# A change to a kernel

A Trainium2 kernel in Tile for eight cores. Each change is traced through the code before it is run; then its result is given, and at the end why.

## The inputs

From the reference program:

~~~python
D_MODEL = 1024
BATCH = 1
SEQ = 1024
DEPTH = 1
CHUNK = 64
EPS = 1e-6
CONV_CH = D_MODEL
CONV_WIDTH = 31
SGU_CH = D_MODEL
SGU_GROUPS = 8
SGU_GROUP_CH = SGU_CH // SGU_GROUPS
SGU_BLOCK = 128
IN_WIDTH = 2 * CONV_CH + 2 * SGU_CH + 2 * D_MODEL
PEER_HEADS = 8
PEER_N_KEYS = 128
PEER_N_EXPERTS = PEER_N_KEYS * PEER_N_KEYS
PEER_TOPK = 16
PEER_D_KEY = 256
PEER_D_HALF = PEER_D_KEY // 2
PEER_TOKEN_BLOCK = 128
kernel_name = "hybrid_conv_sgu_peer_adaln_block"
_drawn_inputs = setup_float32
def setup_float32(seed: int = 0) -> dict:
    key = jax.random.key(0)
    ks = jax.random.split(key, 24)
    f32 = jnp.float32
    L, D = DEPTH, D_MODEL
    def nrm(k, shape, scale):
        return jax.random.normal(k, shape, f32) * scale
    return {
        "x": nrm(ks[0], (BATCH, SEQ, D), 1.0),
        "c": nrm(ks[1], (BATCH, D), 1.0),
        "w_ada": nrm(ks[2], (L, D, 6 * D), 0.5 * D ** -0.5),
        "b_ada": nrm(ks[3], (L, 6 * D), 0.01),
        "g_norm1": 1.0 + nrm(ks[4], (L, D), 0.02),
        "w_in": nrm(ks[5], (L, D, IN_WIDTH), D ** -0.5),
        "conv_dw_w": nrm(ks[6], (L, CONV_WIDTH, CONV_CH), CONV_WIDTH ** -0.5),
        "conv_dw_b": nrm(ks[7], (L, CONV_CH), 0.01),
        "conv_ln_g": 1.0 + nrm(ks[8], (L, CONV_CH), 0.02),
        "conv_ln_b": nrm(ks[9], (L, CONV_CH), 0.01),
        "w_conv_out": nrm(ks[10], (L, CONV_CH, D), CONV_CH ** -0.5),
        "sgu_ln_g": 1.0 + nrm(ks[11], (L, SGU_CH), 0.02),
        "sgu_ln_b": nrm(ks[12], (L, SGU_CH), 0.01),
        "w_spatial": nrm(ks[13], (L, SGU_GROUPS, SGU_BLOCK, SGU_BLOCK), SGU_BLOCK ** -0.5),
        "b_spatial": 1.0 + nrm(ks[14], (L, SGU_GROUPS, SGU_BLOCK), 0.02),
        "w_sgu_out": nrm(ks[15], (L, SGU_CH, D), SGU_CH ** -0.5),
        "w_out": nrm(ks[16], (L, D, D), D ** -0.5),
        "g_norm2": 1.0 + nrm(ks[17], (L, D), 0.02),
        "w_query": nrm(ks[18], (L, D, PEER_HEADS * PEER_D_KEY), D ** -0.5),
        "sub_keys": nrm(ks[19], (L, PEER_HEADS, 2, PEER_N_KEYS, PEER_D_HALF), PEER_D_HALF ** -0.5),
        "expert_u": nrm(ks[20], (L, PEER_N_EXPERTS, D), D ** -0.5),
        "expert_v": nrm(ks[21], (L, PEER_N_EXPERTS, D), 1.0),
        "g_final": 1.0 + nrm(ks[22], (D,), 0.02),
    }
def setup_float32(seed=0):
    import zlib
    import numpy as np
    out = dict(_drawn_inputs(seed))
    spreads = {}
    factors = {'g_norm1': 3.98,
     'conv_dw_b': 64.0,
     'conv_ln_g': 200.0,
     'conv_ln_b': 200.0,
     'sgu_ln_g': 99.017,
     'sgu_ln_b': 200.0,
     'b_spatial': 85.835,
     'g_final': 22.046,
     'g_norm2': 46.895}
    for name, (base, spread) in spreads.items():
        noise = np.random.default_rng([zlib.crc32(name.encode()), seed]).standard_normal(out[name].shape)
        drawn = base * np.exp(spread * noise) if base else spread * noise
        out[name] = jnp.asarray(drawn.astype(out[name].dtype))
    for name, factor in factors.items():
        out[name] = (out[name] * factor).astype(out[name].dtype)
    return out
def setup_inputs():
    return {k: jnp.asarray(v).astype(jnp.bfloat16) for k, v in setup_float32(0).items()}
~~~

## The kernel

This version passes the check below. Parts that the changes do not touch are left out, as marked.

~~~python
from concourse import mybir
import concourse.bass as bass
from concourse.masks import make_identity
from concourse.kernels.custom_comms.mesh import tile_mesh_einops_device
BF = mybir.dt.bfloat16
F32 = mybir.dt.float32
U32 = mybir.dt.uint32
ALU = mybir.AluOpType
ACT = mybir.ActivationFunctionType
AX = mybir.AxisListType
EIGHT = ("core_a", "core_b", "hbm")
GROUPS = [list(range(8))]
EPS = 1e-6
DVE_TAPS = 19
ND = 96
NS = 32
STEPS = 32
PT = 32
GT = 7
GS = 9
SPANS = ((0, 32, 0), (32, 32, 32), (64, 16, 96), (80, 16, 0), (96, 32, 64))
def input_shard_spec():
    return {
        "w_ada": (None, None, EIGHT),
        "b_ada": (None, EIGHT),
        "conv_dw_w": (None, None, EIGHT),
        "conv_dw_b": (None, EIGHT),
    }
def kernel(tc, ins, outs):
    nc = tc.nc
    V, S, T = nc.vector, nc.scalar, nc.tensor
    pid = nc.sync.partition_id()
    def a2a(out, in_, pattern):
        tile_mesh_einops_device(tc, out, in_, rearrange=pattern, replica_groups=GROUPS)
    def gather(out, in_, pattern):
        tile_mesh_einops_device(tc, out, in_, repeat=pattern, replica_groups=GROUPS)
    with tc.sbuf_pool(name="sb", bufs=1) as pool, tc.psum_pool(name="ps", bufs=1) as pp, \
            tc.manual_schedule(engines={mybir.EngineType.PE, mybir.EngineType.SP, mybir.EngineType.DVE, mybir.EngineType.Activation, mybir.EngineType.Pool}):
        def t2(shape, dtype=BF, name="t2"):
            return pool.tile(shape, dtype, name=name, tag="t2k", bufs=8)
        def t4(shape, dtype=F32, name="t4"):
            return pool.tile(shape, dtype, name=name, tag="t4k", bufs=4)
        def mm(shape, dtype=F32, name="mm"):
            return pp.tile(shape, dtype, name=name, tag="mm", bufs=6)
        def sm(shape, dtype=F32, name="sm"):
            return pp.tile(shape, dtype, name=name, tag="sm", bufs=2)
        def keep(shape, dtype, name):
            return pool.tile(shape, dtype, name=name)
# ... lines 49 to 60 left out
        def rsqrt(out, in_, scale=1.0):
            n, f = out.shape
            V.tensor_scalar(out=out, in0=in_, scalar1=scale, scalar2=EPS, op0=ALU.mult, op1=ALU.add)
            nc.gpsimd.tensor_tensor(out=out, in0=out, in1=mhalf[0:n, 0:f], op=ALU.pow)
# ... lines 65 to 67 left out
        DEP = mybir.DependencyInfo(mybir.DependencyClass.Sync, mybir.DependencyReason.DATA)
        def load(out, in_, after=None):
            d = nc.sync.dma_start(out=out, in_=in_)
            if after is not None:
                tc.add_manual_dep(d.ins, after.ins.name, DEP, reason="keep the exchange's path free")
            if len(issued) >= 4:
                tc.add_manual_dep(d.ins, issued[-4].ins.name, DEP, reason="pace the loads")
            issued.append(d)
        def rows(eng, tile_, dst, ap, n):
            eng.dma_start(out=tile_[dst:dst + n, :], in_=ap.rearrange("o (r c) -> (o r) c", c=128))
        rows(nc.sync, cr, 0, ins["c"][:, :], 8)
        rows(S, cr, 8, ins["b_ada"][:, :], 6)
        rows(S, cr, 14, ins["g_norm1"][:, :], 8)
        xt = pool.tile([128, 8, 1024], BF, name="xt", tag="s16a")
        for i in range(4):
            nc.sync.dma_start(out=xt[:, i, :], in_=ins["x"][0, i * 128:(i + 1) * 128, :])
        wada = pool.tile([128, 8, 768], BF, name="wada", tag="wada")
        wav = ins["w_ada"][0].rearrange("(k p) c -> p k c", p=128)
        for q in range(4):
            nc.sync.dma_start(out=wada[:, 2 * q:2 * q + 2, :], in_=wav[:, 2 * q:2 * q + 2, :])
        win = pool.tile([128, 6, 8, 128], BF, name="win", tag="gr0")
        wiv = ins["w_in"][0].rearrange("(k p) (s g c) -> p s k g c", p=128, s=6, g=8)
        def load_win(s_, eng_load):
            eng_load(win[:, s_], wiv[:, s_, :, bass.ds(pid, 1), :].rearrange("p k o c -> p k (o c)"))
        for s_ in (1, 0):
            load_win(s_, lambda o, i: nc.sync.dma_start(out=o, in_=i))
        nc.sync.dma_start(out=vr[0:31, :], in_=ins["conv_dw_w"][0])
        rows(nc.sync, vr, 31, ins["conv_dw_b"][:, :], 1)
        rows(nc.sync, vr, 32, ins["conv_ln_g"][:, :], 8)
        rows(nc.sync, vr, 40, ins["conv_ln_b"][:, :], 8)
        rows(nc.sync, vr, 48, ins["g_norm2"][:, :], 8)
        nc.sync.dma_start(out=vr[56:64, :], in_=ins["g_final"].rearrange("(r c) -> r c", c=128))
        UT = pool.tile([128, 8, 2048], BF, name="UT", tag="s32u")
        sgu = pool.tile([128, 6, 1024], BF, name="sgu", tag="s32q")
        wsr, gB, bB, bsB, xo, dr_ = (sgu[:, i, :] for i in range(6))
        wsr = wsr.rearrange("p (g j) -> p g j", g=8)
        dr = dr_.rearrange("p (g j) -> p g j", g=8)
        cps = sm([128, 22], BF, name="cps")
        T.transpose(cps[:], cr[0:22, :], ident[0:22, 0:22])
        vc = keep([128, 22], F32, "vc")
        V.tensor_copy(vc[:], cps[:])
        th = keep([128, 8], F32, "thc")
        S.activation(out=th[:], in_=vc[:, 0:8], func=ACT.Tanh, scale=0.5)
        cs = keep([128, 8], F32, "cs")
        V.scalar_tensor_tensor(out=cs[:], in0=th[:], scalar=1.0, in1=vc[:, 0:8], op0=ALU.add, op1=ALU.mult)
        c2 = keep([128, 8, 2], BF, "c2")
        V.tensor_scalar(out=c2[:, :, 0], in0=cs[:], scalar1=0.5, scalar2=None, op0=ALU.mult)
        V.scalar_tensor_tensor(out=c2[:, :, 1], in0=cs[:], scalar=0.5, in1=c2[:, :, 0], op0=ALU.mult, op1=ALU.subtract)
        ssq = keep([128, 8], F32, "ssq")
        rr = keep([128, 8], F32, "rr")
        def stats(hf):
            for i in range(4 * hf, 4 * hf + 4):
                junk = UT[:, i, 0:1024]
                if i % 2 == 0:
                    S.activation(out=junk, in_=xt[:, i, :], func=ACT.Square, accum_out=ssq[:, i:i + 1])
                else:
                    V.scalar_tensor_tensor(out=junk, in0=xt[:, i, :], scalar=1.0, in1=xt[:, i, :],
                                           op0=ALU.mult, op1=ALU.mult, accum_out=ssq[:, i:i + 1])
            cl = slice(4 * hf, 4 * hf + 4)
            rsqrt(rr[:, cl], ssq[:, cl], 1.0 / 1024)
        def diag(hf):
            for i in range(4 * hf, 4 * hf + 4):
                if i % 2:
                    S.activation(out=dr[:, i, :], in_=ident[:], func=ACT.Copy, scale=rr[:, i:i + 1])
                else:
                    V.tensor_scalar(out=dr[:, i, :], in0=ident[:], scalar1=rr[:, i:i + 1], scalar2=None, op0=ALU.mult)
        nT = pool.tile([128, 8, 1024], BF, name="nT", tag="s16b")
        def xhat_mm(hf, k):
            ps = mm([128, 512], name="xps")
            for i in range(4):
                T.matmul(ps[:, i * 128:(i + 1) * 128], lhsT=xt[:, 4 * hf + i, k * 128:(k + 1) * 128],
                         rhs=dr[:, 4 * hf + i, :], start=True, stop=True)
            return ps
        def xhat_out(hf, k, ps):
            dst = nT[:, k, hf * 512:(hf + 1) * 512]
            if k % 2 == 0:
                S.activation(out=dst, in_=ps[:], func=ACT.Identity, scale=sc1[:, k:k + 1], bias=modT[:, k:k + 1])
            else:
                V.tensor_scalar(out=dst, in0=ps[:], scalar1=sc1[:, k:k + 1], scalar2=modT[:, k:k + 1],
                                op0=ALU.mult, op1=ALU.add)
        stats(0)
# ... lines 149 to 151 left out
        for g, ks in ((0, range(6)), (1, range(6, 8))):
            for j in range(6):
                for k in ks:
                    T.matmul(mps[:, g, j, :], lhsT=wada[:, k, j * 128:(j + 1) * 128], rhs=c2[:, k, :],
                             start=(k == ks[0]), stop=(k == ks[-1]))
        modl = keep([128, 6], F32, "modl")
        V.tensor_reduce(out=modl[:], in_=mps[:].rearrange("p g j h -> p j g h"), axis=AX.XY, op=ALU.add)
        modb = keep([128, 6], F32, "modb")
        V.tensor_tensor(out=modb[:], in0=modl[:], in1=vc[:, 8:14], op=ALU.add)
# ... lines 161 to 173 left out
        uring = pool.tile([128, 6, 1024], BF, name="uring", tag="wada")
        uraw = []
        euv = ins["expert_u"].rearrange("o (r i p) d -> (o r) i p d", r=8, p=128)
        def load_u(n):
            for i in range(len(uraw), min(len(uraw) + n, done_u[0] + 6, 16)):
                u_ = uring[:, i % 6, :]
                load(u_, euv[bass.ds(pid, 1), i].rearrange("o p d -> (o p) d"))
                uraw.append(u_)
        done_u = [0]
        def u_transposes(n, pick=lambda i: True):
            for i in range(done_u[0], min(done_u[0] + n, 16)):
                load_u(i + 1 - len(uraw) if i >= len(uraw) else 0)
                ps = sm([128, 8, 128], BF, name="ups")
                for k in range(8):
                    T.transpose(ps[:, k, :], uraw[i][:, k * 128:(k + 1) * 128], ident[:])
                if pick(i):
                    S.activation(out=UT[:, :, i * 128:(i + 1) * 128], in_=ps[:], func=ACT.Copy)
                else:
                    V.tensor_copy(UT[:, :, i * 128:(i + 1) * 128], ps[:])
                done_u[0] += 1
                load_u(1)
        load_u(6)
        wcs = pool.tile([128, 2, 8, 1024], BF, name="wcs", tag="s32w")
# ... lines 197 to 201 left out
        V.scalar_tensor_tensor(out=sc1[:], in0=modT[:, 8:16], scalar=1.0, in1=vc[:, 14:22], op0=ALU.add, op1=ALU.mult)
# ... lines 203 to 206 left out
        def pT(s_, hf):
            ps = mm([128, 512], name="pps")
            for k in range(8):
                T.matmul(ps[:], lhsT=win[:, s_, k, :], rhs=nT[:, k, hf * 512:(hf + 1) * 512], start=(k == 0), stop=(k == 7))
            return ps
        def zhalf(hf):
            pg = pT(1, hf)
            tg = t2([128, 512], F32, name="tg")
            S.activation(out=tg[:], in_=pg[:], func=ACT.Tanh, scale=0.5)
            pv = pT(0, hf)
            V.scalar_tensor_tensor(out=zp[:, 30 + hf * 512:30 + (hf + 1) * 512], in0=tg[:], scalar=1.0, in1=pv[:],
                                   op0=ALU.add, op1=ALU.mult)
        acc = t4([128, 1024], F32, name="acc")
        first = 31 - DVE_TAPS
        def dve_taps(pairs):
            for hf, k in pairs:
                ah = acc[:, hf * 512:(hf + 1) * 512]
                src = zp[:, k + hf * 512:k + hf * 512 + 512]
                if k == first:
                    V.tensor_scalar(out=ah, in0=src, scalar1=dwh[:, k:k + 1], scalar2=dwb, op0=ALU.mult, op1=ALU.add)
                else:
                    V.scalar_tensor_tensor(out=ah, in0=src, scalar=dwh[:, k:k + 1], in1=ah, op0=ALU.mult, op1=ALU.add)
        for k in range(6):
# ... lines 230 to 233 left out
        T.transpose(vps[:], vr[0:64, :], ident[0:64, 0:64])
        vt = keep([128, 64], F32, "vt")
        V.tensor_copy(vt[:], vps[:])
        dwh = keep([128, 31], F32, "dwh")
        V.tensor_scalar(out=dwh[:], in0=vt[:, 0:31], scalar1=0.5, scalar2=None, op0=ALU.mult)
        dwb, lng, lnb, gn2, gfin = vt[:, 31:32], vt[:, 32:40], vt[:, 40:48], vt[:, 48:56], vt[:, 56:64]
        stats(1)
        diag(1)
        zhalf(0)
        for k in range(8):
            xhat_out(1, k, xhat_mm(1, k))
        V.tensor_scalar(out=g1h[:], in0=modT[:, 16:24], scalar1=0.5, scalar2=None, op0=ALU.mult)
        V.scalar_tensor_tensor(out=sc2[:], in0=modT[:, 32:40], scalar=1.0, in1=gn2, op0=ALU.add, op1=ALU.mult)
        dve_taps([(0, k) for k in range(first, first + 4)])
        zhalf(1)
        dg = keep([128, first, 128], BF, "dg")
        vs = t2([128, 8, 128], name="vs")
        for q in range(2):
            ps = mm([128, 4, 128], name="vps_")
            for i in range(4):
                for k in range(8):
                    T.matmul(ps[:, i, :], lhsT=nT[:, k, (4 * q + i) * 128:(4 * q + i + 1) * 128], rhs=win[:, 3, k, :],
                             start=(k == 0), stop=(k == 7))
            S.activation(out=vs[:, 4 * q:4 * q + 4, :], in_=ps[:], func=ACT.Copy)
            for k in range(q * first // 2, (q + 1) * first // 2):
                S.activation(out=dg[:, k, :], in_=ident[:], func=ACT.Copy, scale=dwh[:, k:k + 1])
        nc.gpsimd.memset(wsr[0:64, :, 64:128], 0.0)
        vrx = t2([128, 8, 128], name="vrx")
        a2a(vrx[:], vs[:], "R p S f -> S p R f")
        us = t2([128, 8, 128], name="us")
        for hf in range(2):
            ps = pT(2, hf)
            S.activation(out=us[:].rearrange("p a b -> p (a b)")[:, hf * 512:(hf + 1) * 512], in_=ps[:], func=ACT.Copy)
        ur = t2([128, 8, 128], name="ur")
        a2a(ur[:], us[:], "R p S f -> S p R f")
        def conv_mm(hf):
            ps = mm([128, 512], name="cps")
            for k in range(first):
                T.matmul(ps[:], lhsT=dg[:, k, :], rhs=zp[:, k + hf * 512:k + hf * 512 + 512], start=(k == 0), stop=(k == first - 1))
            return ps
        zs = t2([128, 8, 128], name="zs")
        def conv_out(hf, ps):
            V.tensor_tensor(out=zs[:].rearrange("p a b -> p (a b)")[:, hf * 512:(hf + 1) * 512], in0=ps[:],
                            in1=acc[:, hf * 512:(hf + 1) * 512], op=ALU.add)
        h0 = [(0, k) for k in range(first + 4, 31)]
        h1 = [(1, k) for k in range(first, 31)]
        both = [x for pr in zip(h0, h1) for x in pr]
        dve_taps(both[:14])
        c0 = conv_mm(0)
        vflat = vrx[:].rearrange("p a b -> p (a b)")
        st6 = keep([128, 2, 6], F32, "st6")
# ... lines 285 to 287 left out
        V.bn_aggr(out=mv[:], in_=st6[:])
        vrs = keep([128, 1], F32, "vrs")
        rsqrt(vrs[:], mv[:, 1:2])
        dve_taps(both[14:])
        conv_out(0, c0)
        vh = t2([128, 1024], name="vh")
        V.tensor_scalar(out=vh[:], in0=vflat, scalar1=mv[:, 0:1], scalar2=vrs[:], op0=ALU.subtract, op1=ALU.mult)
        V.tensor_tensor(out=vh[:], in0=vh[:], in1=gB, op=ALU.mult)
        vl = t2([128, 1024], name="vl")
        V.tensor_tensor(out=vl[:], in0=vh[:], in1=bB, op=ALU.add)
# ... lines 298 to 300 left out
        wsT = t2([128, 8, 128], name="wsT")
        S.activation(out=wsT[:], in_=wps[:], func=ACT.Copy)
        xps = sm([128, 8, 128], BF, name="xops")
        for k in range(8):
            T.transpose(xps[:, k, :], xo[:, k * 128:(k + 1) * 128], ident[:])
        xoT = t2([128, 8, 128], name="xoT")
        S.activation(out=xoT[:], in_=xps[:], func=ACT.Copy)
        c1 = conv_mm(1)
        dve_taps(h1[len(h0):])
        conv_out(1, c1)
        zr = t2([128, 8, 128], name="zr")
        gs_ = pool.tile([128, 8, 2, 128], BF, name="gs_", tag="t4k", bufs=4)
        for s_ in (4, 5):
            for hf in range(2):
                ps = pT(s_, hf)
                S.activation(out=gs_[:, 4 * hf:4 * hf + 4, s_ - 4, :], in_=ps[:].rearrange("p (a b) -> p a b", a=4),
                             func=ACT.Tanh, scale=0.5)
            if s_ == 4:
                for q in range(8):
                    load(wcs[:, 1, q:q + 1], wsv[:, q:q + 1])
                u_transposes(7)
        gr = pool.tile([128, 8, 2, 128], BF, name="gr", tag="t4k", bufs=4)
        a2a(zr[:], zs[:], "R p S f -> S p R f")
        a2a(gr[:].rearrange("p r s f -> p r (s f)"), gs_[:].rearrange("p r s f -> p r (s f)"), "R p S f -> S p R f")
        for q in range(8):
            load(wcs[:, 0, q:q + 1], wcv[:, q:q + 1])
# ... lines 327 to 338 left out
        u_transposes(3)
        zsq = S.activation(out=zq[:, 0:4, :], in_=zr[:, 0:4, :], func=ACT.Square)
        V.tensor_tensor(out=zq[:, 4:8, :], in0=zr[:, 4:8, :], in1=zr[:, 4:8, :], op=ALU.mult)
        load_u(6)
        wo = pool.tile([128, 8, 1024], BF, name="wo", tag="s16a")
# ... lines 344 to 348 left out
        wq = pool.tile([128, 8, 2048], BF, name="wq", tag="s32q")
# ... lines 350 to 358 left out
        V.scalar_tensor_tensor(out=var[:], in0=mu[:, 0:1], scalar=-1.0, in1=mu[:, 0:1], op0=ALU.mult, op1=ALU.mult)
        V.tensor_tensor(out=var[:], in0=var[:], in1=mu[:, 1:2], op=ALU.add)
        V.tensor_scalar(out=var[:], in0=var[:], scalar1=0.0, scalar2=None, op0=ALU.max)
# ... lines 362 to 364 left out
        V.tensor_scalar(out=dz[:, 0, :], in0=identf[:], scalar1=mu[:, 0:1], scalar2=rs[:], op0=ALU.mult, op1=ALU.mult)
        V.tensor_scalar(out=dz[:, 1, :], in0=identf[:], scalar1=rs[:], scalar2=None, op0=ALU.mult)
        mb = t4([128, 8, 128], F32, name="mb")
        def proj(q, w, src):
            ps = mm([128, 4, 128], name="prj")
            for i in range(4):
                for k in range(8):
                    T.matmul(ps[:, i, :], lhsT=w[:, k, (4 * q + i) * 128:(4 * q + i + 1) * 128], rhs=src[:, k, :],
                             start=(k == 0), stop=(k == 7))
            return ps
# ... lines 375 to 419 left out
        V.tensor_scalar(out=dn[:], in0=identf[:], scalar1=r2[:], scalar2=None, op0=ALU.mult)
        skT = t4([128, 16, 128], BF, name="skT")
        def sk_transposes(q):
            ps = sm([128, 8, 128], BF, name="skps")
            for i in range(8):
                T.transpose(ps[:, i, :], skr[:, 8 * q + i, :], ident[:])
            return ps
        sk0 = sk_transposes(0)
        S.activation(out=skT[:, 0:8, :], in_=sk0[:], func=ACT.Copy)
# ... lines 429 to 443 left out
        n2a = pool.tile([128, 8, 8, ND], BF, name="n2a", tag="s16b")
# ... lines 445 to 447 left out
        key = pool.tile([128, 16, 128], U32, name="key", tag="s16a")
# ... lines 449 to 463 left out
        topk = pool.tile([128, 2400], U32, name="topk", tag="gr0")
        used = [0]
        def carve(a, b, dtype):
            n = a * b
            ap = topk[:, used[0]:used[0] + n]
            used[0] += n
            if dtype != U32:
                ap = ap.bitcast(dtype)
            return ap.rearrange("p (a b) -> p a b", a=a)
# ... lines 473 to 485 left out
        Vt = pool.tile([128, 16, 1024], BF, name="Vt", tag="s32q")
# ... lines 487 to 489 left out
        ga_ = pool.tile([128, 16384], BF, name="ga_", tag="s32w")
        ga = ga_[:, 0:16 * 8 * ND].rearrange("p (i r t) -> p i r t", i=16, r=8)
        def phase_a(st):
            i, th_ = divmod(st, 2)
            ps = mm([128, 4, ND], name="aps")
            for k in range(8):
                T.matmul(ps[:], lhsT=UT[:, k, i * 128:(i + 1) * 128], rhs=n2a[:, 4 * th_:4 * th_ + 4, k, 0:ND],
                         start=(k == 0), stop=(k == 7))
            S.activation(out=ga[:, i, 4 * th_:4 * th_ + 4, :], in_=ps[:], func=ACT.Gelu_apprx_tanh)
        phase_a(0)
        scores(3, pend)
        n2r = t2([128, 8, 128], name="n2r")
        for st in range(1, GT):
            phase_a(st)
            if st in (2, 3):
                ps = mm([128, 4, 128], name="nrp")
                for i in range(4):
                    T.matmul(ps[:, i, :], lhsT=n2x[:, 4 * (st - 2) + i].rearrange("p j t -> p (j t)"), rhs=ident[:], start=True, stop=True)
                S.activation(out=n2r[:, 4 * (st - 2):4 * (st - 2) + 4, :], in_=ps[:], func=ACT.Copy)
        tvu = tv.bitcast(U32)
        ix = carve(16, 16, U32)
        V.tensor_scalar(out=ix, in0=tvu, scalar1=127, scalar2=None, op0=ALU.bitwise_and)
        val = carve(16, 16, U32)
        V.tensor_scalar(out=val, in0=tvu, scalar1=0xFFFFFF80, scalar2=None, op0=ALU.bitwise_and)
        ixh = carve(8, 16, U32)
        ixv = ix.rearrange("p (h two) j -> p h two j", two=2)
        valv = val.bitcast(F32).rearrange("p (h two) j -> p h two j", two=2)
        V.tensor_scalar(out=ixh, in0=ixv[:, :, 0, :], scalar1=7, scalar2=None, op0=ALU.logical_shift_left)
        cand = carve(8, 50, F32)
        ce = carve(8, 50, U32)
        def candidates(out, first_, second, op):
            off = 0
            for a, nb in ((0, 16), (1, 8), (2, 5), (3, 4), (4, 3)):
                V.tensor_tensor(out=out[:, :, off:off + nb], in0=first_[:, :, a:a + 1].to_broadcast([128, 8, nb]),
                                in1=second[:, :, 0:nb], op=op)
                off += nb
            for a in (5, 6, 7):
                V.tensor_tensor(out=out[:, :, off:off + 2], in0=first_[:, :, a:a + 1].to_broadcast([128, 8, 2]),
                                in1=second[:, :, 0:2], op=op)
                off += 2
            V.tensor_tensor(out=out[:, :, off:off + 8], in0=first_[:, :, 8:16],
                            in1=second[:, :, 0:1].to_broadcast([128, 8, 8]), op=op)
        candidates(cand, valv[:, :, 0, :], valv[:, :, 1, :], ALU.add)
        candidates(ce, ixh, ixv[:, :, 1, :], ALU.bitwise_or)
        m1 = keep([128, 8], F32, "m1")
        V.tensor_scalar(out=m1[:], in0=cand[:, :, 0], scalar1=1.0, scalar2=None, op0=ALU.add)
        V.tensor_tensor(out=cand, in0=cand, in1=m1[:].unsqueeze(2).to_broadcast([128, 8, 50]), op=ALU.subtract)
        V.scalar_tensor_tensor(out=ce, in0=cand.bitcast(U32), scalar=0xFFFFC000, in1=ce,
                               op0=ALU.bitwise_and, op1=ALU.bitwise_or)
# ... lines 539 to 547 left out
        d2 = carve(8, 16, U32)
        V.tensor_scalar(out=d2, in0=kvu, scalar1=0xFFFFC000, scalar2=None, op0=ALU.bitwise_and)
        e1 = carve(8, 16, U32)
        V.tensor_scalar(out=e1, in0=kvu, scalar1=0x3F80, scalar2=7, op0=ALU.bitwise_and, op1=ALU.logical_shift_right)
        e2 = carve(8, 16, U32)
        V.tensor_scalar(out=e2, in0=kvu, scalar1=127, scalar2=None, op0=ALU.bitwise_and)
        trio = keep([128, 3, 128], BF, "trio")
        V.tensor_copy(trio[:, 0, :], e1.rearrange("p h j -> p (h j)"))
        V.tensor_copy(trio[:, 1, :], e2.rearrange("p h j -> p (h j)"))
        ex = carve(8, 16, F32)
        S.activation(out=ex, in_=d2.bitcast(F32), func=ACT.Exp, bias=1.0)
        esum = keep([128, 8], F32, "esum")
        V.tensor_reduce(out=esum[:], in_=ex, axis=AX.X, op=ALU.add)
        einv = keep([128, 8], F32, "einv")
        V.reciprocal(einv[:], esum[:])
        V.tensor_tensor(out=trio[:, 2, :].rearrange("p (h j) -> p h j", h=8), in0=ex,
                        in1=einv[:].unsqueeze(2).to_broadcast([128, 8, 16]), op=ALU.mult)
        pick = t2([128, 4, 128], name="pick")
        nc.gpsimd.memset(pick[:], 0.0)
        for j in range(4):
            nc.gpsimd.tensor_copy(pick[:, j, j * NS:(j + 1) * NS], ident[:, ND:128])
        sel = keep([128, NS], BF, "sel")
        nc.gpsimd.tensor_copy(sel[:], ident[:, 0:NS])
        for j in range(1, 4):
            nc.gpsimd.tensor_tensor(out=sel[:], in0=sel[:], in1=ident[:, j * NS:(j + 1) * NS], op=ALU.add)
        iot = t2([128, 128, 8], name="iot")
        nc.gpsimd.iota(iot[:], pattern=[[1, 128], [0, 8]], base=0, channel_multiplier=0, allow_small_or_imprecise_dtypes=True)
        for st in range(GT, GS):
            phase_a(st)
        tps = sm([128, 3, 128], BF, name="tps")
        for i in range(3):
            T.transpose(tps[:, i, :], trio[:, i, :], ident[:])
        triT = keep([128, 3, 128], BF, "triT")
        sxp = mm([128, 3, STEPS], name="sxp")
        for j in range(4):
            T.matmul(sxp[:], lhsT=pick[:, j, :], rhs=trio[:].rearrange("p r (s j) -> p r s j", j=4)[:, :, :, j],
                     start=(j == 0), stop=(j == 3))
        sx = keep([128, 3, STEPS], F32, "sx")
        V.tensor_copy(sx[:], sxp[:])
        sidx = keep([128, STEPS], U32, "sidx")
        V.scalar_tensor_tensor(out=sidx[:], in0=sx[:, 0, :], scalar=128.0, in1=sx[:, 1, :], op0=ALU.mult, op1=ALU.add)
        V.tensor_copy(triT[:], tps[:])
        gt_early = pool.tile([128, 2, 8, 16, PT], BF, name="gt_early", tag="gr0")
        Gr, Gsend = [gt_early[:, 0], gt_early[:, 1], ga_[:, 16 * 8 * ND:].rearrange("p (r i t) -> p r i t", r=8, i=16)], []
        def send_g(p, dst):
            a2a(dst.rearrange("p r i t -> p r (i t)"), Gsend[p][:].rearrange("p (s i) t -> p s (i t)", s=8), "R p S f -> S p R f")
        def one_hots(ch):
            t0 = ch * 8
            oa = t2([128, 128, 8], name="oa")
            ob = t2([128, 128, 8], name="ob")
            def bc(r):
                return triT[:, r, t0:t0 + 8].unsqueeze(1).to_broadcast([128, 128, 8])
            V.tensor_tensor(out=oa[:], in0=iot[:], in1=bc(0), op=ALU.is_equal)
            V.tensor_tensor(out=ob[:], in0=iot[:], in1=bc(1), op=ALU.is_equal)
            V.tensor_tensor(out=ob[:], in0=ob[:], in1=bc(2), op=ALU.mult)
            return oa, ob
        def gate_chunk(ch, oa, ob):
            p, c0 = divmod(ch, PT // 8)
            if c0 == 0:
                Gsend.append(pool.tile([128, 128, PT], BF, name="Gs", tag="s16a" if p % 2 else "wada"))
            for q in range(2):
                ps = mm([128, 4, 128], name="gps")
                for t in range(4):
                    T.matmul(ps[:, t, :], lhsT=ob[:, :, q * 4 + t], rhs=oa[:, :, q * 4 + t], start=True, stop=True)
                l0 = c0 * 8 + q * 4
                S.activation(out=Gsend[p][:, :, l0:l0 + 4], in_=ps[:].rearrange("p t j -> p j t"), func=ACT.Copy)
            if c0 == PT // 8 - 1:
                send_g(p, Gr[p])
        def gate_mult(p, i):
            t0, n, _ = SPANS[p]
            V.tensor_tensor(out=ga[:, i, :, t0:t0 + n], in0=ga[:, i, :, t0:t0 + n],
                            in1=Gr[t0 // PT][:, :, i, t0 % PT:t0 % PT + n], op=ALU.mult)
        def fetch(dst, table, st):
            nc.gpsimd.indirect_dma_start(out=dst, out_offset=None, in_=ins[table][0],
                                         in_offset=bass.IndirectOffsetOnAxis(ap=sidx[:, st:st + 1], axis=0))
        urows, nxt = {}, [0, 0, 0]
        dots = keep([128, STEPS], F32, "dots")
        hs = keep([128, STEPS], F32, "hs")
        hsel = keep([128, STEPS, NS], BF, "hsel")
        def fetch_u(n):
            for st in range(nxt[0], min(nxt[0] + n, STEPS)):
                if st % 2 == 0:
                    t_ = t4([128, 2, 1024], BF, name="urow")
                    urows[st], urows[st + 1] = t_[:, 0], t_[:, 1]
                fetch(urows[st], "expert_u", st)
                nxt[0] += 1
        def dot(n):
            for st in range(nxt[1], min(nxt[1] + n, STEPS)):
                r_ = urows.pop(st)
                V.tensor_tensor(out=r_, in0=r_, in1=n2r[:].rearrange("p k c -> p (k c)"), op=ALU.mult)
                S.activation(out=r_, in_=r_, func=ACT.Copy, accum_out=dots[:, st:st + 1])
                nxt[1] += 1
                if st % 4 == 3:
                    g = slice(st - 3, st + 1)
                    S.activation(out=hs[:, g], in_=dots[:, g], func=ACT.Gelu_apprx_tanh)
                    V.tensor_tensor(out=hs[:, g], in0=hs[:, g], in1=sx[:, 2, g], op=ALU.mult)
                    V.tensor_tensor(out=hsel[:, g, :], in0=sel[:].unsqueeze(1).to_broadcast([128, 4, NS]),
                                    in1=hs[:, g].unsqueeze(2).to_broadcast([128, 4, NS]), op=ALU.mult)
                if st % 2:
                    fetch_u(2)
        def vslot(st):
            return vslots[st % 18]
        def fetch_v(n):
            for st in range(nxt[2], min(nxt[2] + n, STEPS)):
                fetch(vslot(st), "expert_v", st)
                nxt[2] += 1
        NCH = ND // 8
        fetch_u(8)
        oh = {}
        for ch in range(2):
            oh[ch] = one_hots(ch)
        vslots = []
        chunk_at = {GS + 2 + ch * 20 // 12: ch for ch in range(NCH)}
        mults = list(range(16))
        for st in range(GS, 32):
            phase_a(st)
            if st in chunk_at:
                ch = chunk_at[st]
                gate_chunk(ch, *oh.pop(ch))
                if ch + 2 < NCH:
                    oh[ch + 2] = one_hots(ch + 2)
                if ch == 2 * PT // 8 - 1:
                    vbuf = pool.tile([128, 8, 1024], BF, name="vbuf", tag="s16a")
                    vslots += [vbuf[:, i, :] for i in range(8)]
            if st >= GS + 2 and st % 5:
                dot(1)
            if st > 24:
                fetch_v(1)
            if st > 19:
                while mults and mults[0] <= st // 2 - 2 and len(mults) > 2 * (31 - st):
                    gate_mult(0, mults.pop(0))
        for i in mults:
            gate_mult(0, i)
        post = pool.tile([128, 16384], BF, name="post", tag="s32u")
        vslots += [post[:, 6144 + i * 1024:7168 + i * 1024] for i in range(10)]
        yx = sm([128, 8, NS], name="yx")
        def sparse_v(c):
            if c == 0:
                T.matmul(yx[:], lhsT=zero[:], rhs=Vt[:, 0, 0:8 * NS], start=True, stop=False, skip_group_check=True)
            for st in range(4 * c, 4 * c + 4):
                for k in range(8):
                    T.matmul(yx[:, k, :], lhsT=vslot(st)[:, k * 128:(k + 1) * 128], rhs=hsel[:, st, :],
                             start=False, stop=(st == STEPS - 1), skip_group_check=True)
        fin_state = {}
        fin_all = pool.tile([128, 1024], BF, name="fin_all")
        fa_all = pool.tile([128, 8, 1024], BF, name="fa_all", tag="s16b")
        def ysend(p, k0, nk):
            t0, n, _ = SPANS[p]
            o = t0 * 64 + k0 * 8 * n
            return post[:, o:o + nk * 8 * n].rearrange("p (s k t) -> p s k t", s=8, k=nk)
        def residual(p, src, ks):
            t0, n, _ = SPANS[p]
            nk = ks.stop - ks.start
            bc = [128, nk, n]
            if p not in fin_state:
                fin_state[p] = (pool.tile([128, 8, PT], BF, name="hg", bufs=2)[:, :, 0:n], pool.tile([128, 8, PT], BF, name="fq", bufs=2)[:, :, 0:n])
            hg, fq = fin_state[p]
            xs = t2([128, 512], F32, name="xs")[:, 0:nk * n].rearrange("p (k t) -> p k t", k=nk)
            if src is None:
                yr = t4([128, 2048], BF, name="yr")[:, 0:8 * nk * n].rearrange("p (r k t) -> p r k t", r=8, k=nk)
                a2a(yr.rearrange("p r k t -> p r (k t)"), ysend(p, ks.start, nk).rearrange("p s k t -> p s (k t)"), "R p S f -> S p R f")
                V.tensor_reduce(out=xs, in_=yr.rearrange("p r k t -> p k t r"), axis=AX.X, op=ALU.add)
                src = xs
            V.tensor_tensor(out=xs, in0=src, in1=modT[:, 40 + ks.start:40 + ks.stop].unsqueeze(2).to_broadcast(bc), op=ALU.mult)
            V.tensor_tensor(out=xs, in0=xs, in1=hT[:, ks, t0:t0 + n], op=ALU.add)
            S.activation(out=fq[:, ks, :], in_=xs, func=ACT.Square)
            V.tensor_tensor(out=hg[:, ks, :], in0=xs, in1=gfin[:, ks].unsqueeze(2).to_broadcast(bc), op=ALU.mult)
        def norm(p):
            hg, fq = fin_state[p]
            n = SPANS[p][1]
            fps = mm([n, 1], name="fps")
            for k in range(8):
                T.matmul(fps[:], lhsT=fq[:, k, :], rhs=ones[:, 0:1], start=(k == 0), stop=(k == 7))
            fs = pool.tile([PT, 1], F32, name="fs", bufs=2)[0:n]
            V.tensor_copy(fs, fps[:])
            fr = pool.tile([PT, 1], F32, name="fr", bufs=2)[0:n]
            rsqrt(fr, fs)
            ops_ = sm([n, 8, 128], BF, name="ops_")
            for k in range(8):
                T.transpose(ops_[:, k, :], hg[:, k, :], ident[:])
            fin_state[p] = (ops_, fr)
        def finish(p):
            ops_, fr = fin_state[p]
            t0, n, base = SPANS[p]
            fin, fa = fin_all[base:base + n], fa_all[base:base + n]
            V.tensor_scalar(out=fin[:, 0:640], in0=ops_[:, 0:5, :].rearrange("p k d -> p (k d)"), scalar1=fr, scalar2=None, op0=ALU.mult)
            S.activation(out=fin[:, 640:1024], in_=ops_[:, 5:8, :].rearrange("p k d -> p (k d)"), func=ACT.Copy, scale=fr)
            gather(fa, fin, "R p f -> S p R f")
            nc.sync.dma_start(out=outs[0][0].rearrange("(r t) d -> t r d", r=8)[t0:t0 + n], in_=fa)
        def v_step(p, k):
            t0, n, _ = SPANS[p]
            last = p == 3
            ps = mm([128, 8, n], name="yps")
            for i in range(16):
                T.matmul(ps[:], lhsT=Vt[:, i, k * 128:(k + 1) * 128], rhs=ga[:, i, :, t0:t0 + n], start=(i == 0), stop=(i == 15))
            nk = 4 if last else 8
            k0 = k // nk * nk
            S.activation(out=ysend(p, k0, nk)[:, :, k - k0, :], in_=ps[:], func=ACT.Copy)
            if p < 3:
                gate_mult(p + 1, 2 * k)
                gate_mult(p + 1, 2 * k + 1)
            if k == k0 + nk - 1:
                residual(p, None, slice(k0, k0 + nk))
        def chunk(c):
            sparse_v(c)
            if c < 4:
                fetch_v(4)
        for k in range(8):
            v_step(0, k)
            dot(2 if k < 4 else 1)
            if k < 5:
                fetch_v(2)
            if k == 6:
                chunk(0)
        for k in range(8):
            v_step(1, k)
            if k < 4:
                dot(2)
            if k == 2:
                norm(0)
            if k == 3:
                finish(0)
            if k % 2:
                chunk(1 + k // 2)
        for k in range(8):
            v_step(2, k)
            if k == 4:
                norm(1)
            if k == 5:
                finish(1)
            if k in (1, 4, 6):
                chunk(5 + (1, 4, 6).index(k))
        residual(4, yx[:], slice(0, 8))
        for k in range(8):
            v_step(3, k)
            if k == 2:
                norm(4)
                finish(4)
            if k == 5:
                norm(2)
                finish(2)
        norm(3)
        finish(3)
~~~

## The check

Each version is built for the chip and then run in the instruction-level simulator with its race detector on. The run must end, and the outputs must be finite and agree with the reference within bounds. A version can fail by a data race, a semaphore race, a deadlock, NaN or inf, wrong values, a read of memory that it has not written, or a refusal by the build. The simulator fills memory that was never written with NaN and refuses most reads of bytes that still belong to an earlier tile. Tile gives a tile its slot at its first write; tiles of one tag take their slots in the order in which the code first writes them, while other ready work may be reordered; a deadlock over slots is found when the kernel is built.

## Change 1, to the kernel above

~~~diff
--- before.py
+++ after.py
@@ -15,10 +15,10 @@
 ND = 96
 NS = 32
 STEPS = 32
-PT = 32
+PT = 48
 GT = 7
-GS = 9
-SPANS = ((0, 32, 0), (32, 32, 32), (64, 16, 96), (80, 16, 0), (96, 32, 64))
+GS = 10
+SPANS = ((0, 32, 0), (32, 48, 64), (80, 16, 0), (96, 32, 32))
 def input_shard_spec():
     return {
         "w_ada": (None, None, EIGHT),
@@ -98,7 +98,7 @@
         rows(nc.sync, vr, 48, ins["g_norm2"][:, :], 8)
         nc.sync.dma_start(out=vr[56:64, :], in_=ins["g_final"].rearrange("(r c) -> r c", c=128))
         UT = pool.tile([128, 8, 2048], BF, name="UT", tag="s32u")
-        sgu = pool.tile([128, 6, 1024], BF, name="sgu", tag="s32q")
+        sgu = pool.tile([128, 8, 1024], BF, name="sgu", tag="s32q")
         wsr, gB, bB, bsB, xo, dr_ = (sgu[:, i, :] for i in range(6))
         wsr = wsr.rearrange("p (g j) -> p g j", g=8)
         dr = dr_.rearrange("p (g j) -> p g j", g=8)
@@ -246,7 +246,7 @@
         V.scalar_tensor_tensor(out=sc2[:], in0=modT[:, 32:40], scalar=1.0, in1=gn2, op0=ALU.add, op1=ALU.mult)
         dve_taps([(0, k) for k in range(first, first + 4)])
         zhalf(1)
-        dg = keep([128, first, 128], BF, "dg")
+        dg = sgu[:, 6:8, :].rearrange("p a b -> p (a b)")[:, 0:first * 128].rearrange("p (k c) -> p k c", k=first)
         vs = t2([128, 8, 128], name="vs")
         for q in range(2):
             ps = mm([128, 4, 128], name="vps_")
@@ -587,8 +587,12 @@
         sidx = keep([128, STEPS], U32, "sidx")
         V.scalar_tensor_tensor(out=sidx[:], in0=sx[:, 0, :], scalar=128.0, in1=sx[:, 1, :], op0=ALU.mult, op1=ALU.add)
         V.tensor_copy(triT[:], tps[:])
-        gt_early = pool.tile([128, 2, 8, 16, PT], BF, name="gt_early", tag="gr0")
-        Gr, Gsend = [gt_early[:, 0], gt_early[:, 1], ga_[:, 16 * 8 * ND:].rearrange("p (r i t) -> p r i t", r=8, i=16)], []
+        gt_early = pool.tile([128, 8192], BF, name="gt_early", tag="gr0")
+        chunk_span = [p for p in range(3) for _ in range(SPANS[p][1] // 8)]
+        def gate_view(ap, p):
+            return ap.rearrange("p (r i t) -> p r i t", r=8, i=16)
+        Gr = [gate_view(ga_[:, 16 * 8 * ND:], 0), gate_view(gt_early[:, 0:6144], 1), gate_view(gt_early[:, 6144:], 2)]
+        Gsend = []
         def send_g(p, dst):
             a2a(dst.rearrange("p r i t -> p r (i t)"), Gsend[p][:].rearrange("p (s i) t -> p s (i t)", s=8), "R p S f -> S p R f")
         def one_hots(ch):
@@ -602,21 +606,23 @@
             V.tensor_tensor(out=ob[:], in0=ob[:], in1=bc(2), op=ALU.mult)
             return oa, ob
         def gate_chunk(ch, oa, ob):
-            p, c0 = divmod(ch, PT // 8)
+            p = chunk_span[ch]
+            t0, n, _ = SPANS[p]
+            c0 = ch - t0 // 8
             if c0 == 0:
-                Gsend.append(pool.tile([128, 128, PT], BF, name="Gs", tag="s16a" if p % 2 else "wada"))
+                Gsend.append(pool.tile([128, 128, n], BF, name="Gs", tag=("s16a", "wada", "t4k")[p], bufs=(1, 1, 4)[p]))
             for q in range(2):
                 ps = mm([128, 4, 128], name="gps")
                 for t in range(4):
                     T.matmul(ps[:, t, :], lhsT=ob[:, :, q * 4 + t], rhs=oa[:, :, q * 4 + t], start=True, stop=True)
                 l0 = c0 * 8 + q * 4
                 S.activation(out=Gsend[p][:, :, l0:l0 + 4], in_=ps[:].rearrange("p t j -> p j t"), func=ACT.Copy)
-            if c0 == PT // 8 - 1:
+            if c0 == n // 8 - 1:
                 send_g(p, Gr[p])
         def gate_mult(p, i):
             t0, n, _ = SPANS[p]
             V.tensor_tensor(out=ga[:, i, :, t0:t0 + n], in0=ga[:, i, :, t0:t0 + n],
-                            in1=Gr[t0 // PT][:, :, i, t0 % PT:t0 % PT + n], op=ALU.mult)
+                            in1=Gr[p][:, :, i, :], op=ALU.mult)
         def fetch(dst, table, st):
             nc.gpsimd.indirect_dma_start(out=dst, out_offset=None, in_=ins[table][0],
                                          in_offset=bass.IndirectOffsetOnAxis(ap=sidx[:, st:st + 1], axis=0))
@@ -631,22 +637,32 @@
                     urows[st], urows[st + 1] = t_[:, 0], t_[:, 1]
                 fetch(urows[st], "expert_u", st)
                 nxt[0] += 1
-        def dot(n):
+        hdone = [0]
+        def dot(n, by_dve=False):
             for st in range(nxt[1], min(nxt[1] + n, STEPS)):
                 r_ = urows.pop(st)
-                V.tensor_tensor(out=r_, in0=r_, in1=n2r[:].rearrange("p k c -> p (k c)"), op=ALU.mult)
-                S.activation(out=r_, in_=r_, func=ACT.Copy, accum_out=dots[:, st:st + 1])
+                if by_dve:
+                    V.scalar_tensor_tensor(out=r_, in0=r_, scalar=1.0, in1=n2r[:].rearrange("p k c -> p (k c)"),
+                                           op0=ALU.mult, op1=ALU.mult, accum_out=dots[:, st:st + 1])
+                else:
+                    V.tensor_tensor(out=r_, in0=r_, in1=n2r[:].rearrange("p k c -> p (k c)"), op=ALU.mult)
+                    S.activation(out=r_, in_=r_, func=ACT.Copy, accum_out=dots[:, st:st + 1])
                 nxt[1] += 1
-                if st % 4 == 3:
-                    g = slice(st - 3, st + 1)
-                    S.activation(out=hs[:, g], in_=dots[:, g], func=ACT.Gelu_apprx_tanh)
-                    V.tensor_tensor(out=hs[:, g], in0=hs[:, g], in1=sx[:, 2, g], op=ALU.mult)
-                    V.tensor_tensor(out=hsel[:, g, :], in0=sel[:].unsqueeze(1).to_broadcast([128, 4, NS]),
-                                    in1=hs[:, g].unsqueeze(2).to_broadcast([128, 4, NS]), op=ALU.mult)
                 if st % 2:
                     fetch_u(2)
+                if st % 4 == 1:
+                    weigh(st // 4)
+        def weigh(groups):
+            if groups > hdone[0]:
+                g = slice(4 * hdone[0], 4 * groups)
+                n = g.stop - g.start
+                hdone[0] = groups
+                S.activation(out=hs[:, g], in_=dots[:, g], func=ACT.Gelu_apprx_tanh)
+                V.tensor_tensor(out=hs[:, g], in0=hs[:, g], in1=sx[:, 2, g], op=ALU.mult)
+                V.tensor_tensor(out=hsel[:, g, :], in0=sel[:].unsqueeze(1).to_broadcast([128, n, NS]),
+                                in1=hs[:, g].unsqueeze(2).to_broadcast([128, n, NS]), op=ALU.mult)
         def vslot(st):
-            return vslots[st % 18]
+            return vslots[st % 24]
         def fetch_v(n):
             for st in range(nxt[2], min(nxt[2] + n, STEPS)):
                 fetch(vslot(st), "expert_v", st)
@@ -666,12 +682,15 @@
                 gate_chunk(ch, *oh.pop(ch))
                 if ch + 2 < NCH:
                     oh[ch + 2] = one_hots(ch + 2)
-                if ch == 2 * PT // 8 - 1:
+                if ch == 3:
                     vbuf = pool.tile([128, 8, 1024], BF, name="vbuf", tag="s16a")
                     vslots += [vbuf[:, i, :] for i in range(8)]
-            if st >= GS + 2 and st % 5:
-                dot(1)
-            if st > 24:
+                if ch == 9:
+                    vbuf2 = pool.tile([128, 6, 1024], BF, name="vbuf2", tag="wada")
+                    vslots += [vbuf2[:, i, :] for i in range(6)]
+            if st >= GS + 2 and st % 7:
+                dot(1, st % 3 == 0)
+            if (19 < st < 28) or st > 29:
                 fetch_v(1)
             if st > 19:
                 while mults and mults[0] <= st // 2 - 2 and len(mults) > 2 * (31 - st):
@@ -734,57 +753,45 @@
             S.activation(out=fin[:, 640:1024], in_=ops_[:, 5:8, :].rearrange("p k d -> p (k d)"), func=ACT.Copy, scale=fr)
             gather(fa, fin, "R p f -> S p R f")
             nc.sync.dma_start(out=outs[0][0].rearrange("(r t) d -> t r d", r=8)[t0:t0 + n], in_=fa)
-        def v_step(p, k):
+        def v_step(p, k, nk):
             t0, n, _ = SPANS[p]
-            last = p == 3
             ps = mm([128, 8, n], name="yps")
             for i in range(16):
                 T.matmul(ps[:], lhsT=Vt[:, i, k * 128:(k + 1) * 128], rhs=ga[:, i, :, t0:t0 + n], start=(i == 0), stop=(i == 15))
-            nk = 4 if last else 8
-            k0 = k // nk * nk
-            S.activation(out=ysend(p, k0, nk)[:, :, k - k0, :], in_=ps[:], func=ACT.Copy)
-            if p < 3:
+            S.activation(out=ysend(p, k // nk * nk, nk)[:, :, k % nk, :], in_=ps[:], func=ACT.Copy)
+            if p < 2:
                 gate_mult(p + 1, 2 * k)
                 gate_mult(p + 1, 2 * k + 1)
-            if k == k0 + nk - 1:
-                residual(p, None, slice(k0, k0 + nk))
-        def chunk(c):
-            sparse_v(c)
-            if c < 4:
-                fetch_v(4)
         for k in range(8):
-            v_step(0, k)
-            dot(2 if k < 4 else 1)
-            if k < 5:
-                fetch_v(2)
+            v_step(0, k, 8)
+            dot(2 if k % 4 < 3 else 1, k % 2 == 0)
+            fetch_v(1)
+            if k in (5, 7):
+                sparse_v((k - 5) // 2)
+        weigh(STEPS // 4)
+        for k in range(8):
+            v_step(1, k, 4)
+            if k == 0:
+                residual(0, None, slice(0, 8))
+            if k in (1, 2, 4, 5, 6, 7):
+                sparse_v((1, 2, 4, 5, 6, 7).index(k) + 2)
+            fetch_v((3, 3, 3, 3, 2, 2, 2, 2)[k])
+            if k == 3:
+                norm(0)
+                residual(1, None, slice(0, 4))
+            if k == 4:
+                finish(0)
+        residual(1, None, slice(4, 8))
+        residual(3, yx[:], slice(0, 8))
+        for k in range(8):
+            v_step(2, k, 4)
+            if k == 3:
+                norm(3)
+                finish(3)
+                residual(2, None, slice(0, 4))
             if k == 6:
-                chunk(0)
-        for k in range(8):
-            v_step(1, k)
-            if k < 4:
-                dot(2)
-            if k == 2:
-                norm(0)
-            if k == 3:
-                finish(0)
-            if k % 2:
-                chunk(1 + k // 2)
-        for k in range(8):
-            v_step(2, k)
-            if k == 4:
                 norm(1)
-            if k == 5:
                 finish(1)
-            if k in (1, 4, 6):
-                chunk(5 + (1, 4, 6).index(k))
-        residual(4, yx[:], slice(0, 8))
-        for k in range(8):
-            v_step(3, k)
-            if k == 2:
-                norm(4)
-                finish(4)
-            if k == 5:
-                norm(2)
-                finish(2)
-        norm(3)
-        finish(3)
+        residual(2, None, slice(4, 8))
+        norm(2)
+        finish(2)
~~~

### Trace

1. The hunks in order.
 - Constants: PT 48, GS 10, four spans with output bases 0, 64, 0, 32.
 - `sgu` grows to 8 rows on tag s32q, and `dg` becomes a view of rows 6 and 7.
 - `gt_early` is flat (gr0), and `Gr` is three views.
 - `Gsend` tiles use tags s16a, wada, t4k.
 - `dot` gains a DVE form, `weigh` is split out, `vslot` goes modulo 24.
 - The loop adds `vbuf2` (wada) and new dot and fetch conditions.
 - The tail is rewritten: `v_step(p, k, nk)`, and `residual`, `norm`, `finish`, `sparse_v` are called at new places.

2. Does `dg` fit and survive? 12*128 = 1536 elements of 2048 in two rows. `sgu` is 16 KiB, and `wq` on the same tag is 32 KiB, so the slot does not grow. The last reader of `dg` is `conv_mm(1)`, written before `wq` is created. Closed by that order.

3. Do the gate views match? `ga_` has 16384 - 12288 = 4096 = 8*16*32 elements. `gt_early[0:6144]` = 8*16*48, and `6144:8192` = 8*16*16. `chunk_span` is 0 four times, 1 six times, 2 twice, and `c0` runs 0..3, 0..5, 0..1. Each index lands inside its tile.

4. Do output and PSUM shapes hold at n = 48? `yps` takes 8*48*4 = 1536 B, within a 2 KiB bank. `ops_` takes 2048 B on 48 partitions. `fin_all[64:112]` starts at a quadrant. `ysend` for span 1 covers 2048..5120, span 2 covers 5120..6144, and the `post` V slots begin at 6144. `yr` needs at most 2048 elements. These close.

5. Are V slots made before use? `chunk_at` maps 12, 13, 15, 17, 18, 20, 22, 23, 25, 27, 28, 30 to chunks 0..11. `vbuf` comes at st 17; fetches 0..7 run at st 20..27. `vbuf2` comes at st 27 after the send of `Gsend[1]`; fetches 8 and 9 run at st 30 and 31 in its rows. Span 0 of the tail adds 8 (18), and the next phase reaches 21, 24, 27, 30, 32. Fetch 24 reuses slot 0, last read in `sparse_v(0)` at k = 5 of the first phase. No early reuse.

6. Can the third send buffer get a t4k slot? Its tag has 4 slots, shared with `urow`. `fetch_u(8)` first fills all four with pairs 0..3. Each odd `dot` is followed by `fetch_u(2)`, so a freed slot is claimed for the next pair at once. Dots run when `st >= 12` and `st % 7`: st 12, 13 (2), 15..20 (6), 22..27 (6), giving 14 by the end of st 27. Seven pairs are consumed, seven more are fetched: pairs 7, 8, 9, 10 hold all four slots.

7. At st 28 chunk 10 has p = 2 and `c0` = 0, so a tile on t4k is created and first written by `S.activation(out=Gsend[p][...])`. It is the twelfth tile after pairs 0..10 in that sequence. No dot is written in st 28, since 28 % 7 is 0. A slot comes free only when pair 7 is finished by dots 14 and 15, written at st 29 and 30.

8. Can dots 14 and 15 run first? At st 29, 29 % 3 is 2, so dot 14 takes the ACT form: `S.activation(out=r_, in_=r_, func=ACT.Copy, accum_out=...)`. That ACT instruction is written after the blocked one. `tc.manual_schedule(engines={...})` names PE, SP, DVE, Activation and Pool, so ACT issues in written order; the Trainium skill states that ScalarE's queue is strict FIFO. Pairs 8, 9 and 10 are finished later still. Dot 15 is the DVE form, but pair 7 also needs dot 14. The cycle is: `Gsend[2]` write waits for pair 7's release, which waits for dot 14's ACT read, which stands behind that write. A scheduler free to lift dot 14 ahead would escape it, but the listed engines speak against that.

9. Were other t4k holders possibly free? `acc`, `gs_`, `gr`, `mb` and `skT` only take slots earlier; they add none. `bufs` stays 4. The cycle stands.

10. Do all dots exist? The loop gives 14 + 3 (st 29, 30, 31) = 17. The first tail phase gives 2, 2, 2, 1, 2, 2, 2, 1 = 14. The total is 31, and no later call to `dot` remains; the removed phase-1 `dot(2)` calls used to finish the count. So dot 31 is never issued and `dots[:, 31]` is never written.

11. Who reads it? At dot 29 `weigh(7)` covers columns 0..27. Then `weigh(STEPS // 4)` takes `g = slice(28, 32)` and `S.activation(out=hs[:, g], in_=dots[:, g], ...)` reads column 31. `dots` is a `keep` tile with no memset in the printed lines. That is a second fault: a read of unwritten bytes if the kernel ran.

12. Remaining places. The DVE dot is a legal `scalar_tensor_tensor` with an accumulator, a form `stats` also uses. `hg` and `fq` have two slots: the third use, `residual(3)`, follows `norm(0)`, and the fourth, `residual(2, ..., 0:4)`, follows `norm(3)`. `finish(3)` precedes `norm(1)`, so the one `sm` slot beside `yx` turns over. `finish(2)` rewrites `fin_all[0:16]` after span 0's gather, a dependency visible on the tile.

13. Weighing. Two independent faults remain. The slot cycle between `Gsend[2]` and pair 7 is met while the kernel is built, before any value exists. The missing dot 31 would be met only at run time, as a read of unwritten bytes. A deadlock over t4k slots is the forecast, with the unwritten column as fallback should the builder reorder ACT work.

Verdict before the run: it deadlocks (chance of passing: 3 in 100).

### Result

The version deadlocked.

~~~text
concourse.bass_interp.DeadlockException: Deadlock detected!
Tile aps_2278 (needed by I-2279, InstMatmult from kernel.py::496) is waiting for a slot of tag 'mm' of pool 'ps' (bufs=6); all of that tag's slots are held by aps_2223, aps_2237, gps_2209, gps_2215, gps_2247, gps_2253.
Tile Gs_2208 (needed by I-2214, InstActivation from kernel.py::619) is waiting for a slot of tag 't4k' of pool 'sb' (bufs=4); all of that tag's slots are held by urow_1977, urow_2061, urow_2119, urow_2183.
If the tiles on a line above must be live at the same time, raise bufs= for their tag or give some of them another tag.
Core 0, ins I-2220, InstActivation from kernel.py::619 deadlocked waiting for instruction I-2214, InstActivation from kernel.py::619 to start in instruction I-2220
Core 0, ins I-2232, InstActivation from kernel.py::498 deadlocked waiting for instruction I-2220, InstActivation from kernel.py::619 to start in instruction I-2232
Core 0, ins I-2234, InstActivation from kernel.py::649 deadlocked waiting for instruction I-2232, InstActivation from kernel.py::498 to start in instruction I-2234
Core 0, ins I-2246, InstActivation from kernel.py::498 deadlocked waiting for instruction I-2234, InstActivation from kernel.py::649 to start in instruction I-2246
Core 0, ins I-2252, InstActivation from kernel.py::619 deadlocked waiting for instruction I-2246, InstActivation from kernel.py::498 to start in instruction I-2252
Core 0, ins I-2258, InstActivation from kernel.py::619 deadlocked waiting for instruction I-2252, InstActivation from kernel.py::619 to start in instruction I-2258
Core 0, ins I-2263, InstRemoteDMABroadcastHostgenTriggerAnt from custom_comms/mesh.py::144 deadlocked waiting for instruction I-2220, InstActivation from kernel.py::619 to complete in instruction I-2263
Core 0, ins I-2263, InstRemoteDMABroadcastHostgenTriggerAnt from custom_comms/mesh.py::144 deadlocked waiting for instruction I-2252, InstActivation from kernel.py::619 to complete in instruction I-2263
[cut]
~~~

## Trying a fix

Steps 6 to 8 found it: `Gs_2208` is `Gsend[2]`, the four `urow` holders are pairs 7 to 10, and the `mm` line and printed Activation waits follow from blocked I-2214; the message is cut. A repair must fetch pair 10 after chunk 11, and supply step 10's missing dot 31.

~~~diff
--- before.py
+++ after.py
@@ -649,5 +649,5 @@
                     S.activation(out=r_, in_=r_, func=ACT.Copy, accum_out=dots[:, st:st + 1])
                 nxt[1] += 1
-                if st % 2:
+                if st % 2 and st != 13:
                     fetch_u(2)
                 if st % 4 == 1:
@@ -689,4 +689,6 @@
                     vbuf2 = pool.tile([128, 6, 1024], BF, name="vbuf2", tag="wada")
                     vslots += [vbuf2[:, i, :] for i in range(6)]
+                if ch == 11:
+                    fetch_u(2)
             if st >= GS + 2 and st % 7:
                 dot(1, st % 3 == 0)
@@ -765,5 +767,5 @@
         for k in range(8):
             v_step(0, k, 8)
-            dot(2 if k % 4 < 3 else 1, k % 2 == 0)
+            dot(2 if k < 7 else 1, k % 2 == 0)
             fetch_v(1)
             if k in (5, 7):
~~~

At st 28 only pairs 7, 8 and 9 hold t4k slots, so `Gsend[2]` takes pair 6's. Pair 10 is fetched after the send at st 30, and dots 15, 17, 19, 21 and 23 bring pairs 11 to 15. Dots total 17 + 15 = 32, so column 31 is written. No space is added. The risk is a fault in the rewritten tail that the deadlock hid, or the net growth of `hg` and `fq`; neither shows in the printed counts. Chance of passing: 82 in 100.

The patched version passed the check.

The run confirms that the patched version passes, though it was not run on a chip. The patch cures the slot cycle for the check and gives up pair 10's early fetch. The `dot(2 if k < 7 else 1, ...)` hunk was not tested alone. "must fetch pair 10 after chunk 11" is too strong: another slot for `Gsend[2]` would also do. "neither shows in the printed counts" is false of `hg` and `fq`: they grow by 1 KiB, and `dg` gives back 3 KiB.

## Why change 1 failed

The rule, from the code and the message: under `tc.manual_schedule(engines={...})` a tile's first write must not stand, on a listed engine, before the read that frees its slot or before anything that this read waits for. Before the change `tag="s16a" if p % 2 else "wada"` kept every send buffer off the t4k tag, so the `urow` ring could hold all four slots without blocking one.

On a chip. The build stops while the instructions are being ordered, so no program exists and nothing reaches a chip.

The trace in hindsight. The forecast was right, by the real cause. Steps 6 to 8 decided it, and the message settles step 8's doubt about a scheduler that lifts dot 14 ahead.

A false step: step 12, "the one `sm` slot beside `yx`". `residual(3, yx[:], slice(0, 8))`, the last read of `yx`, is written before `norm(3)` and `norm(1)`, so `yx` need not hold a slot there; that the slots turn over still stands. Step 11 also words one call too widely: `weigh(6)` at dot 25 leaves `hdone[0]` at 6, so `weigh(7)` at dot 29 takes only columns 24 to 27. Its conclusion about `slice(28, 32)` stands.

The second fault of steps 10 and 11 recounts: 17 + 14 = 31 dots, so `dots[:, 31]` would be read unwritten. No run met it. The patched version issues 17 + 15 = 32.

To carry over. When a buffer moves onto a tag shared with a prefetch ring under a manual schedule, count the live ring tiles at its first write, and if no slot is free, check that no read that must free one stands behind that write on the same engine, or waits for anything that does.
